# A change to a kernel

A Trainium2 kernel in raw Bass. Each change is traced through the code before it is run; then its result is given, and at the end why.

## The inputs

From the reference program:

~~~python
D_MODEL = 1024
BATCH = 1
SEQ = 256
DEPTH = 2
N_MIXERS = 2
N_A = (DEPTH + 1) // 2
N_B = DEPTH // 2
D_RNN = D_MODEL
RG_BLOCKS = 4
RG_BLOCK = D_RNN // RG_BLOCKS
RG_CONV = 4
RG_C = 8.0
GLA_HEADS = 4
GLA_DK = D_MODEL // 2 // GLA_HEADS
GLA_DV = D_MODEL // GLA_HEADS
GLA_RANK = 16
GLA_TAU = 16.0
GLA_CHUNK = 64
GLA_QK = GLA_HEADS * GLA_DK
GLA_IN = 2 * GLA_QK + 2 * D_MODEL + GLA_RANK
D_FF = ((8 * D_MODEL // 3 + 127) // 128) * 128
FFN_CONV = 3
EPS = 1e-6
DEPTH_2 = 4
N_MIXERS_2 = 3
HEAD_DIM = 64
N_HEADS = D_MODEL // HEAD_DIM
MIX_WIDTH = N_HEADS * HEAD_DIM
ROT_DIM = HEAD_DIM // 4
ROPE_THETA = 500000.0
Q_BLOCK = 128
IDX_HEADS = 8
IDX_DIM = 64
IDX_ROT = IDX_DIM // 4
TOPK_MAX = 256
DSA_BLOCK = 32
FOX_HEADS = N_HEADS
MLA_HEADS = N_HEADS
MLA_NOPE = 64
MLA_ROPE = 32
MLA_V = 64
Q_LORA = 384
KV_LORA = 256
D_FF_2 = 2816
ALPHA = (2.0 * DEPTH_2) ** 0.25
BETA = (8.0 * DEPTH_2) ** -0.25
LN_EPS = 1e-5
RMS_EPS = 1e-6
N_DSA = (DEPTH_2 + 2) // 3
def setup_inputs(seed=0):
    out = dict(first_inputs(seed))
    for name, value in second_inputs(seed + 1).items():
        if name != "x":
            out[name + "_2"] = value
    return out
def setup_inputs(seed=0):
    import zlib
    import numpy as np
    out = dict(_drawn_inputs(seed))
    spreads = {}
    factors = {'ffn_conv_b': 5.353,
     'rg_conv_b': 3.688,
     'rg_ba': 8.0,
     'rg_bx': 8.0,
     'gla_b_alpha': 8.0,
     'mla_q_norm_g_2': 8.0,
     'mla_kv_norm_g_2': 8.0}
    for name, (base, spread) in spreads.items():
        noise = np.random.default_rng([zlib.crc32(name.encode()), seed]).standard_normal(out[name].shape)
        drawn = base * np.exp(spread * noise) if base else spread * noise
        out[name] = __import__('jax').numpy.asarray(drawn.astype(out[name].dtype))
    for name, factor in factors.items():
        out[name] = (out[name] * factor).astype(out[name].dtype)
    return out
~~~

## The kernel

This version passes the check below. Parts that the changes do not touch are left out, as marked.

~~~python
from contextlib import ExitStack
import numpy as np
import concourse.bass as bass
from concourse import mybir
F32 = mybir.dt.float32
F32R = mybir.dt.float32r
I32 = mybir.dt.int32
ALU = mybir.AluOpType
ACT = mybir.ActivationFunctionType
AXX = mybir.AxisListType.X
P = 128
D = 1024
# ... lines 13 to 22 left out
def offsets(items):
    at, out = 0, {}
# ... lines 25 to 69 left out
UNITS = stage_units()
FIRST = [sum(len(s) for s in UNITS[:n]) for n in range(len(UNITS) + 1)]
NU = FIRST[-1]
class Events:
    def __init__(self):
        self.count, self.at, self.final = {}, {}, False
    def up(self, sem, *names, by=1):
        n = self.count[sem.num] = self.count.get(sem.num, 0) + by
        for name in names:
            assert not self.final or self.at[name] == (sem, n), name
            self.at[name] = (sem, n)
        return sem, by
    def on(self, *name):
        return self.at[name] if self.final else self.at.get(name, (None, 0))
    def now(self, sem):
        return sem, self.count.get(sem.num, 0)
class Blank:
    def then_inc(self, sem, by):
        return self
# ... lines 89 to 93 left out
class Queue:
    def __init__(self, e):
        self.e, self.seen = e, {}
    def wait_ge(self, sem, value):
        if value and value > self.seen.get(sem.num, 0):
            self.seen[sem.num] = value
            self.e.wait_ge(sem, value)
def background():
    pieces, taken = {}, {}
# ... lines 103 to 106 left out
    after = [FIRST[1] + 6 + 3 * i + j for i in range(8) for j in (0, 0, 0, 0, 2, 2)]
    after += [FIRST[3] + 3 + 3 * i for i in range(8)]
    for n, h in enumerate(after, 24):
        pieces.setdefault(h, []).append(n)
        if n >= 72:
            loads.setdefault(FIRST[3] + 4 if n < 75 else after[n - 27] + 6, []).append(n)
        v, half = 2 + n // 8, n // 4 % 2
        if n % 4 == 3 and v not in (8, 9, 10):
            if n >= 72:
                sums.setdefault(h + 2, []).append((v, half))
            elif (h - FIRST[1]) % 3:
                sums.setdefault(h + 2, []).append((v, half))
                taken.setdefault(h + 3, []).append((v, half))
# ... lines 120 to 126 stand in the diff
    return pieces, sums, taken, loads, 24 + len(after)
def program(nc, W, A2, xin, pvd, cnd, normg, adab, lng, lnb, glag, out):
    ctx = ExitStack()
    with ctx:
        def sb(name, shape, dt=F32):
            return ctx.enter_context(nc.sbuf_tensor(name, shape, dt))
        def sem(name):
            return ctx.enter_context(nc.semaphore(name))
# ... lines 135 to 165 left out
        acc = ctx.enter_context(nc.psum_tensor("acc", [P, 4, 512], F32))
        cbs = ctx.enter_context(nc.psum_tensor("cb", [P, 2, 512], F32))
        cb = [cbs[:, i, :] for i in range(2)]
        mbs = ctx.enter_context(nc.psum_tensor("mb", [P, 2, 512], F32))
        mb = [mbs[:, i, :] for i in range(2)]
        s_mm, s_hi, s_lo = sem("s_mm"), sem("s_hi"), sem("s_lo")
        s_ac, s_dv, s_po = sem("s_ac"), sem("s_dv"), sem("s_po")
# ... lines 173 to 176 left out
        s_pv, s_c0, s_c1, s_cm, s_adr, s_x, s_gl, s_out = (
            sem(f"s_{n}") for n in ("pv", "c0", "c1", "cm", "adr", "x", "gl", "out"))
        ev = Events()
        up, on, now = ev.up, ev.on, ev.now
# ... lines 181 to 197 left out
        def c3(ap, a):
            return ap.rearrange("p (a b) -> p a b", a=a)
        def arena(*sizes):
            at, outs = 0, []
            for n in sizes:
                outs.append(AR[:, at:at + n])
                at += n
            return outs
        def acc_t(t):
            return acc[:, 2 * t:2 * t + 2, :].rearrange("p a b -> p (a b)")
# ... lines 208 to 211 left out
        pieces, sums, taken, loads, npieces = background()
# ... lines 213 to 228 left out
        def psum(bank):
            kind, i = bank
            return acc[:, i, :] if kind == "acc" else cb[i] if kind == "cb" else mb[i]
# ... lines 232 to 234 left out
        def view(key):
            return psum(where[key])
        rg_xc, rg_rr, rg_ig, rg_aa = (c3(v, 8) for v in arena(2048, 2048, 2048, 2048))
        rg_conv = [cb[j % 2] for j in range(4)]
# ... lines 239 to 247 stand in the diff
        LEVELS = (128, 64, 32, 16, 8, 4, 2, 1)
        def score_tiles(b):
            return [(0, 1)] if b == 128 else [(0, 0), (1, 1)]
        def halves(ap, b):
            return ap.rearrange("p (n two b) -> p n two b", two=2, b=b)
        d_q, d_k, d_ix, d_kd, d_qT, d_kT, d_wk, d_scr = arena(2048, 2048, 1168, 256, 2048, 2048, 512, 3072)
# ... lines 254 to 257 left out
        f_q, f_k, f_c, f_l, f_e, f_cq, f_scr, f_p = arena(2048, 2048, 256, 256, 256, 32, 2048, 6144)
# ... lines 259 to 271 left out
        f_PT, at = [], 0
        for t, _ in by_head:
# ... lines 274 to 298 left out
        def tail(name):
            S, W, T = (lambda *a: [("step", i) for i in a]), (lambda *a: [("weigh", i) for i in a]), lambda t, g: [("turn", t, g)]
# ... lines 301 to 303 left out
            if name == "mla":
                return (W(0, 1, 2, 3) + S(9) + W(4, 5, 6, 7) + T(0, 0) + T(0, 1),
                        S(10) + S(11) + S(12) + W(8, 9) + S(13) + S(14) + W(10, 11) + S(15) + W(12, 13) + T(1, 0) + S(17)
                        + W(14, 15) + T(1, 1))
            return (S(11) + W(4, 5, 6, 7) + T(0, 0) + T(0, 1),
                    S(12) + S(13) + W(8, 9) + S(14) + S(15) + W(10, 11) + S(17) + W(12, 13) + T(1, 0) + W(14, 15) + T(1, 1))
# ... lines 310 to 316 stand in the diff
                ring[kind] ^= kind == "cb" or block[0] >= FIRST[4]
                return kind, i
            def claim(at, key):
                if at in held:
                    q.wait_ge(*on("free", held[at]))
                held[at], where[key] = key, at
                return psum(at)
            def unit():
                h = block[0]
                block[0] += 1
                q.wait_ge(*on("hi", h))
                q.wait_ge(*on("lo", h))
                return h, whi[h % NH], wlo[h % NH]
# ... lines 330 to 332 left out
            def turn(b, t):
                src = turned_from(b)
                for half in range(2):
                    to = claim(("acc", 2 * t + half), ("turn", b, t, half))
                    q.wait_ge(*(on("normed", b, t, half) if b == 0 else on("normed", b, t)))
                    for j in range(4):
# ... lines 339 to 346 stand in the diff
            def hook(h):
                for v, half in sums.get(h, ()):
                    vector_sum(v, half)
            def chan(key, at, b, beside=None, every=0):
                h, wh, wl = unit()
                to = claim(at, key)
# ... lines 353 to 410 left out
            def rows_units(kss, lh, ll, ready, key, first=False, last=False, width=1024, between=None, beside=None,
# ... lines 412 to 417 left out
                for t in range(2):
                    tk = slice(t * 128, t * 128 + 128)
# ... lines 420 to 467 left out
            def ffn(n):
# ... lines 469 to 471 left out
                for t in range(2):
                    tk = slice(t * 128, t * 128 + 128)
# ... lines 474 to 533 left out
            def rglru(n):
# ... lines 535 to 553 left out
                for i in range(2):
                    held["acc", i], held["cb", i] = ("input", 0), ("input", 1)
                hook(h0)
                hook(h1)
                for j in range(4):
                    chan(("gel", j), ("acc", 3 - j % 2), n)
                def ready(t, k):
                    q.wait_ge(*on("yh", k // 2))
                    q.wait_ge(*on("yl", k // 2))
                out_units(n, lambda k: rg_xh[:, k, :], lambda k: rg_xl[:, k, :], ready)
            def gla(n):
                h, wh, wl = unit()
# ... lines 566 to 571 stand in the diff
                        turned_ready(n, t, k // 4)
                        for m, (a, y) in enumerate(((wh, hTh), (wh, hTl), (wl, hTh))):
                            ins = pe.matmul(to[:, tk], a[:, k * 128:k * 128 + 128], y[:, k, tk],
                                            start=k == 0 and m == 0, stop=k == 7 and m == 2)
                ins.then_inc(*up(s_mm, ("full", ("za",))))
                for hp in range(2):
                    to = claim(bank("cb"), ("zp", hp))
                    q.wait_ge(*on("zh"))
                    q.wait_ge(*on("zl"))
                    for j in range(2):
                        w = slice(1024 + (2 * hp + j) * 128, 1024 + (2 * hp + j) * 128 + 128)
                        for m, (a, y) in enumerate(((wh, g_zh), (wh, g_zl), (wl, g_zh))):
# ... lines 584 to 596 stand in the diff
                            ins = pe.matmul(to[:, hd * 128:hd * 128 + 128], a4[:, hd, tk * 128:tk * 128 + 128],
                                            b4[:, hd, tq * 128:tq * 128 + 128], start=True, stop=True)
                        ins.then_inc(*up(s_mm, ("full", ("sc", b, tk))))
# ... lines 600 to 607 stand in the diff
                        q.wait_ge(*on("attn"))
                        q.wait_ge(*on("gv", 1))
                        for j in range(2):
                            hd = 2 * hp + j
                            for kt in range(t + 1):
                                lhs = g_AT4[:, t, hd, :] if kt == t else g_AO3[:, hd, :]
# ... lines 614 to 619 stand in the diff
                    for j in range(4):
                        i = 4 * half + j
                        ins = pe.transpose(to[:, j * 128:j * 128 + 128], z[:, t, i * 128:i * 128 + 128], ident)
                    ins.then_inc(*up(s_mm, ("full", ("gy", t, half))))
                def beside_rows():
# ... lines 625 to 639 stand in the diff
            def scores_of(name, parts, kind, ready):
                to = [claim(bank(kind), (name, "s", i)) for i in parts]
                for i in parts:
                    ready(i)
# ... lines 644 to 665 left out
            def turn_share(name, i):
# ... lines 667 to 669 left out
                q.wait_ge(*on(name, "exp", i))
# ... lines 671 to 673 left out
            def weigh(name, i):
                t, h0 = order[name][i]
                g = h0 // 8
                at, key = ("acc", 2 * t + g), (name, "o", t, g)
# ... lines 678 to 694 left out
            def step(name, s, kind, ready):
                scores, turns = steps(name)[s]
# ... lines 697 to 919 left out
            for u in range(0, NADA, 2):
                q.wait_ge(*on("raw", u))
                for k in (u, u + 1):
                    for half in range(2):
                        c0 = (k % 2) * 1024 + half * 512
# ... lines 925 to 945 left out
        def scalar_program(q):
            ac = q.e
# ... lines 948 to 960 left out
            def copy(to, src, *names, scale=1.0):
                ac.activation(to, src, ACT.Copy, scale=scale).then_inc(*up(s_ac, *names))
# ... lines 963 to 968 left out
            def norm(b, t):
                _, _, scale = mods[b]
# ... lines 971 to 1017 left out
            def unit(h):
                highs(h + NH)
# ... lines 1020 to 1024 left out
            def ffn(n):
# ... lines 1026 to 1040 left out
                def taps(p, i, key, to):
                    w, bias = "fw%d" % (n // 2), "fb%d" % (n // 2)
                    c0 = (22 if i else 0) + 2 * p
# ... lines 1044 to 1076 left out
                        taps(1, 0, ("up", n, 1, 0), tmp(0, 1))
# ... lines 1078 to 1083 left out
                        taps(p, 0, ("up", n, p, 0), tmp(0, p % 2))
# ... lines 1085 to 1098 left out
                        taps(p, 1, ("up", n, p, 1), tmp(2, p % 2))
# ... lines 1100 to 1112 left out
            def rglru(n):
# ... lines 1114 to 1116 left out
                for j in range(4):
# ... lines 1118 to 1120 left out
                    for i in range(2):
                        c = 2 * j + i
                        ac.activation(rg_xc[:, c, :], p3[:, i, :], ACT.Identity, bias=pvc("rgb", c),
                                      scale=pvc("rgw", 24 + c)).then_inc(*up(s_ac, ("rgtap", j, i)))
# ... lines 1125 to 1129 left out
                for g in range(4):
                    for w2, bias in enumerate(("ba", "bx")):
                        key = ("gate", g, w2)
                        q.wait_ge(*on("full", key))
                        for jc in range(2):
                            c = 2 * g + jc
                            src = view(key)[:, jc * 256:jc * 256 + 256]
                            dst = src if w2 else rg_rr[:, c, :]
                            names = [("in", g) if w2 else ("free", key)] if jc else []
                            ac.activation(dst, src, ACT.Sigmoid, bias=pvc(bias, c)).then_inc(*up(s_ac, *names))
# ... lines 1140 to 1142 left out
                for hf in range(2):
                    for c in range(4 * hf, 4 * hf + 4):
                        ac.activation(rg_aa[:, c, :], rg_rr[:, c, :], ACT.Exp, scale=nsp[:, c:c + 1]).then_inc(*up(s_ac))
                    q.wait_ge(*on("gated", 2 + hf))
                    q.wait_ge(*on("xl", 3))
                    for c in range(4 * hf, 4 * hf + 4):
                        ac.activation(rg_in[hf][:, c % 4, :], rg_rr[:, c, :], ACT.Tanh, scale=sp4[:, c:c + 1]).then_inc(
# ... lines 1150 to 1154 left out
                for hf in range(2):
                    ac.activation(rg_in[hf], rg_in[hf], ACT.Sqrt).then_inc(*up(s_ac, ("rgroot", hf)))
# ... lines 1157 to 1160 left out
                for j in range(4):
# ... lines 1162 to 1169 left out
                    ac.activation(sj, c3(view(("gel", j)), 2) if j > 1 else sj, ACT.Gelu_apprx_tanh).then_inc(
# ... lines 1171 to 1180 left out
            def gla(n):
                h = FIRST[n]
                second(n)
                q.wait_ge(*on("full", ("za",)))
                copy(g_zh, view(("za",))[:, 0:256], ("zh",))
                q.wait_ge(*on("full", ("zp", 1)))
                unit(h)
                q.wait_ge(*on("zmin"))
# ... lines 1189 to 1202 stand in the diff
                    ac.activation(halves(g_EE, b)[:, :, 1, :], halves(S, b)[:, :, 1, :], ACT.Exp, scale=1.0 / 16).then_inc(
# ... lines 1204 to 1211 stand in the diff
                            q.wait_ge(*on("full", (("gv",), t)))
                            copy(g_v3[:, t, :], acc_t(t), ("gv", t), ("free", (("gv",), t)))
                    unit(h + 5 + i)
                    if i < 7:
# ... lines 1216 to 1226 stand in the diff
                        key = ("go", t, hp)
                        q.wait_ge(*on("full", key))
                        for j in range(2):
                            hd = 2 * hp + j
                            ac.activation(z[:, t, hd * 256:hd * 256 + 256], view(key)[:, j * 256:j * 256 + 256], ACT.Square,
                                          accum_out=ss[:, hd:hd + 1]).then_inc(*up(s_ac, *([("gsq", t)] if hd == 3 else [])))
                    q.wait_ge(*now(s_ac))
                    ac.activation(rs, ss, ACT.Sqrt, bias=ep6, scale=1.0 / 256).then_inc(*up(s_ac, ("groot", t)))
# ... lines 1235 to 1239 left out
            def exps(name, i):
# ... lines 1241 to 1245 left out
                for j in range(2):
                    at = 16 * t + h0 + 2 * j
                    ac.activation(s3[:, j, :], s3[:, j, :], ACT.Exp, bias=nm[:, j:j + 1], accum_out=rs[:, at:at + 1]).then_inc(
# ... lines 1249 to 1269 left out
            def dsa(n, name):
# ... lines 1271 to 1280 left out
                def index(*heads):
                    for hd in heads:
                        q.wait_ge(*on("full", (name, "i", hd)))
                        to = view((name, "i", hd))[:, 0:384]
                        ac.activation(to, to, ACT.Relu, scale=0.125).then_inc(*up(s_ac, (name, "relu", hd)))
# ... lines 1286 to 1327 left out
            def fox(n, name):
# ... lines 1329 to 1335 left out
                ac.activation(f_l, fb, ACT.Identity, bias=pvc("fox")).then_inc(*up(s_ac))
                ac.activation(fb, fb, ACT.Identity, bias=pvc("fox")).then_inc(*up(s_ac, ("flogit",)))
                q.wait_ge(*on("fmin"))
                ac.activation(f_e, f_e, ACT.Exp).then_inc(*up(s_ac))
# ... lines 1340 to 1344 left out
                def qk_out(j, m):
                    key = ("fqk", m, j)
                    q.wait_ge(*on("full", key))
                    copy(c3((f_q, f_k)[m], 8)[:, 2 * j:2 * j + 2, :], c3(view(key), 2), ("fqk", m, j), ("free", key),
                         scale=1.0 if m else 0.125)
# ... lines 1350 to 1372 left out
            def mla(n, name):
                h = FIRST[n]
                second(n)
                def squares(t):
# ... lines 1377 to 1382 left out
                    ac.activation(small(f"mr{t}", 2), ssq, ACT.Sqrt, bias=ep6).then_inc(*up(s_ac, ("mroot", t)))
# ... lines 1384 to 1428 left out
            ac.activation(c8, pvc("c", 0, 8), ACT.Silu).then_inc(*up(s_ac, ("cact",)))
            e1 = small("lp1", 8)
            q.wait_ge(*on("lam"))
            ac.activation(e1, e1, ACT.Exp).then_inc(*up(s_ac, ("elam",)))
# ... lines 1433 to 1446 left out
        def vector_program(q):
            dv = q.e
            def chain():
                q.wait_ge(*now(s_dv))
            def vector_half(v, half):
                key = ("vec", v, half)
                sl = slice(half * 512, half * 512 + 512)
                dst, src, role = mod_row(v)[:, sl], view(key), v % 3
                q.wait_ge(*on("full", key))
                names = [("free", key)] + ([("mod", v)] if half else [])
                if role == 0:
                    dv.tensor_copy(dst, src).then_inc(*up(s_dv, *names))
                    return
                q.wait_ge(*on("row", row_of[v]))
                if role == 1:
                    dv.scalar_tensor_tensor(out=dst, in0=src, scalar=1.0, in1=dst, op0=ALU.add, op1=ALU.mult).then_inc(
                        *up(s_dv, *names))
                else:
                    dv.tensor_tensor(dst, src, dst, ALU.mult).then_inc(*up(s_dv, *names))
            def piece(n):
# ... lines 1467 to 1469 left out
                for k in (k0, k0 + 1):
                    src, names = rows_of(n)[:, k % 2, :], [("pieceused", n)] if k % 2 else []
                    chain()
                    if k == 0:
# ... lines 1474 to 1477 left out
                        dv.scalar_tensor_tensor(out=to[0:24, :], in0=adr, scalar=ident[0:24, i:i + 1], in1=to[0:24, :],
                                                op0=ALU.mult, op1=ALU.add).then_inc(*up(s_dv))
                    elif k < 7:
                        dv.scalar_tensor_tensor(out=to, in0=src, scalar=c8[:, k:k + 1], in1=to, op0=ALU.mult,
                                                op1=ALU.add).then_inc(*up(s_dv, *names))
# ... lines 1483 to 1490 stand in the diff
                for v, half in taken.get(h, ()):
                    vector_half(v, half)
                for n in pieces.get(h, ()):
                    piece(n)
            def unit(h):
                hook(h)
            def gated(b, t):
                gate = mods[b][0]
                yt = acc_t(t)
# ... lines 1500 to 1503 left out
            def norm(b, t):
                gate, shift, scale = mods[b]
# ... lines 1506 to 1508 left out
                if gate is not None:
# ... lines 1510 to 1514 left out
                    dv.scalar_tensor_tensor(out=xt, in0=yt, scalar=s, in1=xt, op0=ALU.mult, op1=ALU.add).then_inc(
# ... lines 1516 to 1518 left out
                if scale is not None:
                    q.wait_ge(*on("x", b, t))
                    q.wait_ge(*on("mod", scale))
                    q.wait_ge(*on("mod", shift))
                    dv.tensor_tensor(zt, xt, mod_row(scale), ALU.mult).then_inc(*up(s_dv, *freed(scale)))
# ... lines 1524 to 1526 left out
                    dv.scalar_tensor_tensor(out=zt, in0=zt, scalar=s, in1=mod_row(shift), op0=ALU.mult,
                                            op1=ALU.add).then_inc(*up(s_dv, ("normed", b, t)))
            def first_norm(t):
# ... lines 1530 to 1533 left out
                for half in range(2):
# ... lines 1535 to 1542 left out
                    dv.tensor_tensor(z[:, t, sl], z[:, t, sl], mod_row(0)[:, sl], ALU.add).then_inc(
                        *up(s_dv, ("normed", 0, t, half), *([("normed", 0, t)] if half else [])))
            def layer_norm(b, t):
# ... lines 1546 to 1558 left out
                dv.scalar_tensor_tensor(out=yt, in0=zt, scalar=nm, in1=gb[r % 2][:, :], op0=ALU.add, op1=ALU.mult).then_inc(
# ... lines 1560 to 1564 left out
                dv.scalar_tensor_tensor(out=xt, in0=yt, scalar=s, in1=gb[(r + 1) % 2][:, :], op0=ALU.mult,
                                        op1=ALU.add).then_inc(
                    *up(s_dv, ("x", b, t), ("normed", b, t),
                        *([("rowfree", r + 1)] if t else []), *([("free", (("sum", b - 1), t))] if stays else [])))
            def low_of(dst, src, high, *names):
                dv.tensor_tensor(dst, src, high.bitcast(F32), ALU.subtract).then_inc(*up(s_dv, *names))
# ... lines 1571 to 1602 left out
            def ffn(n):
# ... lines 1604 to 1614 left out
                def taps(p, i, key, to):
                    w = "fw%d" % (n // 2)
                    c0 = (22 if i else 0) + 2 * p
# ... lines 1618 to 1663 left out
                        taps(p, 0, ("up", n, p, 0), tmp(0, p % 2))
# ... lines 1665 to 1670 left out
                        taps(p, 1, ("up", n, p, 1), tmp(2, p % 2))
# ... lines 1672 to 1681 left out
            def softplus():
# ... lines 1683 to 1687 left out
                dv.tensor_scalar(s1, e1, 2.0, None, ALU.add).then_inc(*up(s_dv))
# ... lines 1689 to 1696 left out
                for n in (15, 13, 11, 9, 7, 5, 3):
                    chain()
                    dv.scalar_tensor_tensor(out=e1, in0=e1, scalar=1.0 / n, in1=s2, op0=ALU.add, op1=ALU.mult).then_inc(*up(s_dv))
                chain()
                dv.scalar_tensor_tensor(out=e1, in0=e1, scalar=1.0, in1=s1, op0=ALU.add, op1=ALU.mult).then_inc(*up(s_dv))
# ... lines 1702 to 1704 left out
                dv.scalar_tensor_tensor(out=e1, in0=e1, scalar=2.0, in1=s2, op0=ALU.mult, op1=ALU.add).then_inc(*up(s_dv))
# ... lines 1706 to 1708 left out
            def rglru(n):
# ... lines 1710 to 1715 left out
                for j in range(4):
# ... lines 1717 to 1719 left out
                    for sh in (1, 2, 3):
# ... lines 1721 to 1723 left out
                        for i in range(2):
# ... lines 1725 to 1730 left out
                            dv.scalar_tensor_tensor(out=(o3 if sh == 3 else rg_xc[:, 2 * j:2 * j + 2, :])[:, i, sh:256], in0=src,
                                                    scalar=w, in1=rg_xc[:, c, sh:256], op0=ALU.mult, op1=ALU.add).then_inc(
# ... lines 1733 to 1752 left out
                for hf in range(2):
# ... lines 1754 to 1760 left out
                    for c in range(4):
                        dv.tensor_tensor_scan(rg_in[hf][:, c, :], rg_aa[:, 4 * hf + c, :], rg_in[hf][:, c, :], 0.0,
                                              ALU.mult, ALU.add).then_inc(*up(s_dv))
# ... lines 1764 to 1769 left out
                    for j in (2 * hf, 2 * hf + 1):
                        sj, si = slice(2 * j, 2 * j + 2), slice(j % 2 * 2, j % 2 * 2 + 2)
# ... lines 1772 to 1775 left out
                        vector_half(3, 1)
                some(4)
                vector_half(4, 0)
                some(2)
# ... lines 1780 to 1786 stand in the diff
                for hp in range(2):
                    key = ("zp", hp)
                    q.wait_ge(*on("full", key))
                    for j in range(2):
                        hd = 2 * hp + j
                        dv.tensor_scalar(g_PP[:, hd * 256:hd * 256 + 256], view(key)[:, j * 256:j * 256 + 256], pvc("bal", hd),
                                         None, ALU.add).then_inc(*up(s_dv, *([("free", key)] if j else [])))
                chain()
# ... lines 1795 to 1800 stand in the diff
                def decays(b):
                    count = 512 // b
                    if 1 < b < 64:
                        q.wait_ge(*on("exp", 2 * b))
                        q.wait_ge(*on("decayed", 2 * b))
                        S4 = halves(g_PP, b)
                        mid = S4[:, :, 0:1, b - 1:b].broadcast_to([P, count, 2, b])
# ... lines 1808 to 1829 stand in the diff
                        q.wait_ge(*on("gqk", j))
                    if b < 128:
                        for tk, _ in score_tiles(2 * b):
                            q.wait_ge(*on("full", ("sc", 2 * b, tk)))
                    dv.tensor_tensor(halves(g_QK, b)[:, :, 1, :], halves(g_q, b)[:, :, 1, :], halves(g_EE, b)[:, :, 1, :],
                                     ALU.mult).then_inc(*up(s_dv))
                    dv.tensor_tensor(halves(g_QK, b)[:, :, 0, :], halves(g_k, b)[:, :, 0, :], halves(g_EE, b)[:, :, 0, :],
                                     ALU.mult).then_inc(*up(s_dv, ("decayed", b)))
                def keep_scores(b):
                    for tk, tq in score_tiles(b):
                        key = ("sc", b, tk)
                        q.wait_ge(*on("full", key))
                        if b == 128:
                            dv.tensor_copy(g_AO, view(key)).then_inc(*up(s_dv, ("free", key)))
                        else:
                            li = {64: 0, 32: 1, 16: 2, 8: 3, 4: 4, 2: 5, 1: 6, 0: 7}[b]
                            mask = c3(cst("lvl"), 8)[:, li:li + 1, :].broadcast_to([P, 4, 128]).bitcast(I32)
                            q.wait_ge(*on("c1"))
                            chain()
                            dv.copy_predicated(g_AT4[:, tk, :, :], mask, c3(view(key), 4)).then_inc(
# ... lines 1850 to 1868 stand in the diff
                    q.wait_ge(*on("groot", t))
                    dv.reciprocal(rs, rs).then_inc(*up(s_dv))
                    chain()
                    for hd in range(4):
                        key, j = ("go", t, hd // 2), hd % 2
                        hs = slice(hd * 256, hd * 256 + 256)
                        dv.scalar_tensor_tensor(out=z[:, t, hs], in0=view(key)[:, j * 256:j * 256 + 256], scalar=rs[:, hd:hd + 1],
                                                in1=g_rt[t][:, hs], op0=ALU.mult, op1=ALU.mult).then_inc(
# ... lines 1877 to 1884 left out
            def biased(name, i):
# ... lines 1886 to 1893 left out
                if name == "fox":
                    for j in range(2):
                        hd = h0 + 2 * j
                        dv.scalar_tensor_tensor(out=s3[:, j, :], in0=p3[:, j, :], scalar=f_cq3[:, t, hd:hd + 1],
                                                in1=masks[name][:, t, 0:nk], op0=ALU.add, op1=ALU.add).then_inc(
                            *up(s_dv, *([("free", key)] if j else [])))
                else:
                    dv.scalar_tensor_tensor(out=s3, in0=p3, scalar=(96.0 if name == "mla" else 64.0) ** -0.5,
                                            in1=masks[name][:, t:t + 1, 0:nk].broadcast_to([P, 2, nk]), op0=ALU.mult,
                                            op1=ALU.add).then_inc(*up(s_dv, ("free", key)))
# ... lines 1904 to 1915 left out
            def step(name, s):
                scores, turns = steps(name)[s]
# ... lines 1918 to 1947 left out
            def copy_out(key, name, t, i0, cnt, dst):
                q.wait_ge(*on("full", (key, t, i0)))
                src = view((key, t, i0))[0:dst.shape[0], 0:cnt * 128]
                dv.tensor_copy(dst[:, i0:i0 + cnt, t * 128:t * 128 + 128], c3(src, cnt)).then_inc(
                    *up(s_dv, (*name, t, i0), ("free", (key, t, i0))))
            def rope(x4, t, half, cos, sin, T, outs, *names):
# ... lines 1954 to 1961 left out
                dv.tensor_tensor(outs[0], x4[:, :, 0, :], T4[:, :, 1, :], ALU.subtract).then_inc(*up(s_dv))
                dv.tensor_tensor(outs[1], x4[:, :, 1, :], T4[:, :, 0, :], ALU.add).then_inc(*up(s_dv, *names))
            def dsa(n, name):
# ... lines 1965 to 1973 left out
                for t in range(2):
                    q.wait_ge(*on("full", ((name, "ix"), t)))
                    dv.tensor_scalar(wsc[:, 8 * t:8 * t + 8], acc_t(t)[:, 576:584], 8.0 ** -0.5, None, ALU.mult).then_inc(*up(s_dv))
# ... lines 1977 to 2033 left out
                dv.tensor_copy(f_cq3, c3(view(key)[:, 0:256], 2)[:, :, 0:16]).then_inc(*up(s_dv, ("free", key)))
# ... lines 2035 to 2038 left out
            def mla(n, name):
                turned(n, 1)
                T = [m_T[:, 512 * t:512 * t + 512] for t in range(2)]
# ... lines 2042 to 2073 left out
                    dv.tensor_copy(m_qrT3[:, :, t * 128:t * 128 + 128], c3(view(key), 4)).then_inc(*up(s_dv, key, ("free", key)))
# ... lines 2075 to 2077 left out
                    dv.tensor_copy(c3(m_kT, 8)[:, 2 * g:2 * g + 2, :], c3(view(key), 2)).then_inc(*up(s_dv, key, ("free", key)))
# ... lines 2079 to 2085 left out
                dv.tensor_copy(m_krT, view(key)[:, 0:256]).then_inc(*up(s_dv, key, ("free", key)))
# ... lines 2087 to 2207 left out
        ev.final, ev.count = True, {}
# ... lines 2209 to 2211 left out
        def _(e):
            tensor_program(Queue(e))
        @block.scalar
        def _(e):
            scalar_program(Queue(e))
        @block.vector
        def _(e):
            vector_program(Queue(e))
        @block.gpsimd
        def _(e):
            pool_program(Queue(e))
        @block.sync
        def _(e):
# ... lines 2225 to 2242 left out
def lay_out(a):
    U = [("ada", v, q) for q in range(4) for v in range(2)] + [s for n in UNITS for s in n]
    W = np.zeros((len(U), P, 2048), np.float32)
# ... lines 2246 to 2249 left out
    for u, s in enumerate(U):
        k = s[0]
        w = W[u]
        if k == "ada":
            _, v, q = s
            m = a["ada_w"][v // 6, q * 256:q * 256 + 256, (v % 6) * D:(v % 6) * D + D]
            w.reshape(P, 2, D)[:] = m.reshape(2, P, D).transpose(1, 0, 2)
        elif k == "chan":
            _, name, i, c0 = s
            w.reshape(P, 8, 256)[:] = a[name][i, :, c0:c0 + 256].reshape(8, P, 256).transpose(1, 0, 2)
        elif k == "both":
            _, name, i, half = s
            m = a[name][i, 512 * half:512 * half + 512].reshape(4, P, 2 * FF).transpose(1, 0, 2)
            w.reshape(P, 4, 512)[:] = np.concatenate([m[:, :, 0:256], m[:, :, FF:FF + 256]], axis=2)
        elif k == "tok":
            _, name, i, j = s
            w.reshape(P, 2, D)[:] = a[name][i, j * 256:j * 256 + 256, :].reshape(2, P, D).transpose(1, 0, 2)
        elif k == "cols":
            _, name, i, j, c0 = s
            w.reshape(P, 2, D)[:] = a[name][i, j * 256:j * 256 + 256, c0:c0 + D].reshape(2, P, D).transpose(1, 0, 2)
        elif k == "three":
            _, name, i, j, c0, n = s
# ... lines 2272 to 2332 left out
~~~

## The check

Each version is built for the chip and then run in the instruction-level simulator with its race detector on. The run must end, and the outputs must be finite and agree with the reference within bounds. A version can fail by a data race, a semaphore race, a deadlock, NaN or inf, wrong values, a read of memory that it has not written, or a refusal by the build. The simulator fills memory that was never written with NaN and refuses most reads of bytes that still belong to an earlier tile.

## Change 1, to the kernel above

~~~diff
--- before.py
+++ after.py
@@ -120,7 +120,8 @@
             else:
                 sums.setdefault(h + 2, []).append((v, half))
                 taken.setdefault(h + 3, []).append((v, half))
-    taken[FIRST[3] - 4] = [(v, half) for v in (8, 9, 10) for half in range(2)]
+    taken[FIRST[2]] = [(v, half) for v in (8, 9) for half in range(2)]
+    taken[FIRST[3] - 4] = [(10, half) for half in range(2)]
     for h in sums:
         if not FIRST[1] <= h < FIRST[2]:
             taken[h] = sums[h]
@@ -239,9 +240,10 @@
         rg_in = [b[:, 0:2, :].rearrange("p a (b c) -> p (a b) c", b=2) for b in (acc, cbs)]
         rg_gg = c3(z[:, :, :].rearrange("p a b -> p (a b)"), 8)
         rg_xh, rg_xl = c3(ARR[:, 0:2048], 8), c3(ARR[:, 2048:4096], 8)
-        g_q, g_k, g_v, _, g_gg, g_QK, g_MS, g_AT, g_AO, g_n = arena(1024, 1024, 2048, 3072, 1024, 1024, 256, 1024, 512, 256)
+        g_q, g_k, g_v, _, g_gg, g_QK, _, g_AT, g_AO, g_n = arena(1024, 1024, 2048, 3072, 1024, 1024, 256, 1024, 512, 256)
         g_rt = [g_gg, g_QK]
         g_PP, g_EE = z[:, 1, :], z[:, 0, :]
+        g_P128, g_MS = acc_t(0), acc[:, 3, 0:256]
         g_q4, g_k4, g_v3, g_AO3 = c3(g_q, 4), c3(g_k, 4), c3(g_v, 2), c3(g_AO, 4)
         g_AT4 = g_AT.rearrange("p (t h b) -> p t h b", t=2, h=4)
         g_zh, g_zl = ARR[:, 0:256], ARR[:, 256:512]
@@ -310,7 +312,7 @@
         def tensor_program(q):
             pe = q.e
             ring = {"cb": 0, "mb": 0}
-            held = {("mb", 1): ("pieces",)}
+            held = {("mb", 1): ("pieces", 0)}
             block = [0]
             def bank(kind):
                 i = ring[kind]
@@ -339,8 +341,8 @@
                         i = 4 * half + j
                         ins = pe.transpose(to[:, j * 128:j * 128 + 128], src[:, t, i * 128:i * 128 + 128], ident)
                     ins.then_inc(*up(s_mm, ("full", ("turn", b, t, half))))
-            def vector_sum(v, half):
-                to = claim(bank("cb" if v < 2 or (v, half) in ((8, 1), (9, 0), (10, 0), (10, 1)) else "mb"), ("vec", v, half))
+            def vector_sum(v, half, at=None):
+                to = claim(at or bank("cb" if v < 2 else "mb"), ("vec", v, half))
                 q.wait_ge(*on("added", v, half))
                 ins = pe.matmul(to, ones[:, 0:128], added_in(v, half), start=True, stop=True)
                 ins.then_inc(*up(s_mm, ("full", ("vec", v, half))))
@@ -566,6 +568,10 @@
                 to = claim(bank("cb"), ("za",))
                 for t in range(2):
                     if t:
+                        for half in range(2):
+                            vector_sum(8, half, ("acc", half))
+                        for half in range(2):
+                            vector_sum(9, half, ("mb", half))
                         turn(n, 1)
                     tk = slice(t * 128, t * 128 + 128)
                     for k in range(8):
@@ -584,13 +590,16 @@
                             ins = pe.matmul(to[:, j * 256:j * 256 + 256], a[:, w], y, start=m == 0, stop=m == 2)
                     ins.then_inc(*up(s_mm, ("full", ("zp", hp)), *([("unit", h)] if hp else [])))
                 hook(h)
+                for i in (0, 1):
+                    held["acc", i] = ("sums128",)
+                held["acc", 3] = ("scanmask",)
                 for j in range(4):
                     chan(("gqk", j), bank("cb"), n)
                 lh, ll = (lambda k: hTh[:, k, :]), (lambda k: hTl[:, k, :])
-                def scores(b):
+                def scores(i, b):
                     a4, b4 = (c3(g_QK, 4), c3(g_QK, 4)) if b else (g_k4, g_q4)
                     for tk, tq in score_tiles(b):
-                        to = claim(bank("mb" if tk == tq == 0 else "cb"), ("sc", b, tk))
+                        to = claim(("mb", i % 2) if tk == tq == 0 else bank("cb"), ("sc", b, tk))
                         if b:
                             q.wait_ge(*on("decayed", b))
                         for hd in range(4):
@@ -600,8 +609,8 @@
                 for i, b in enumerate(LEVELS):
                     j = i % 4
                     rows_unit((2 * j, 2 * j + 1), lh, ll, lambda t, k: None, ("gv" if i < 4 else "gr",), j == 0, j == 3)
-                    scores(b)
-                scores(0)
+                    scores(i, b)
+                scores(8, 0)
                 for t in range(2):
                     for hp in range(2):
                         to = claim(("acc", 2 + hp) if t else bank("cb"), ("go", t, hp))
@@ -614,6 +623,7 @@
                                 ins = pe.matmul(to[:, j * 256:j * 256 + 256], lhs, g_v3[:, kt, hd * 256:hd * 256 + 256],
                                                 start=kt == 0, stop=kt == t)
                         ins.then_inc(*up(s_mm, ("full", ("go", t, hp))))
+                vector_sum(10, 0, ("mb", 0))
                 def turn_result(t, half):
                     to = claim(("acc", 2 + half) if t else bank("cb"), ("gy", t, half))
                     q.wait_ge(*on("gz", t))
@@ -625,15 +635,13 @@
                     for half in range(2):
                         turn_result(1, half)
                         yield
-                    for v in (8, 9, 10):
-                        for half in range(2):
-                            vector_sum(v, half)
-                            yield
                 def ready(t, k):
                     q.wait_ge(*on("gyh", t, k // 4))
                     q.wait_ge(*on("gyl", t, k // 4))
                 turn_result(0, 0)
                 turn_result(0, 1)
+                vector_sum(10, 1, ("mb", 1))
+                held["mb", 1] = ("pieces", 1)
                 beside = beside_rows()
                 rows_units([(2 * j, 2 * j + 1) for j in range(4)], lh, ll, ready, ("sum", n), first=True, last=True,
                            beside=beside, after=12, every=4, at_half=beside, early=[(8, lambda: turn(n + 1, 0))])
@@ -1189,14 +1197,8 @@
                 ac.activation(g_EE, g_EE, ACT.Exp).then_inc(*up(s_ac))
                 q.wait_ge(*now(s_ac))
                 ac.activation(g_EE, g_EE, ACT.Ln, bias=ones[:, 0:1]).then_inc(*up(s_ac, ("zln",)))
-                for j in range(4):
-                    key = ("gqk", j)
-                    q.wait_ge(*on("full", key))
-                    unit(h + 1 + j)
-                    dst = (g_q4 if j < 2 else g_k4)[:, 2 * (j % 2):2 * (j % 2) + 2, :]
-                    copy(dst, c3(view(key), 2), ("gqk", j), ("free", key), scale=128.0 ** -0.5 if j < 2 else 1.0)
                 def decays(b):
-                    S = g_EE if 1 < b < 64 else g_PP if b > 1 else g_gg
+                    S = {128: g_P128, 64: g_PP, 1: g_gg}.get(b, g_EE)
                     q.wait_ge(*on("scan", b))
                     if b < 128:
                         q.wait_ge(*on("decayed", 2 * b))
@@ -1204,8 +1206,16 @@
                         *up(s_ac))
                     q.wait_ge(*on("span", b))
                     ac.activation(halves(g_EE, b)[:, :, 0, :], halves(g_EE, b)[:, :, 0, :], ACT.Exp,
-                                  scale=(-1.0 if 1 < b < 64 else 1.0) / 16).then_inc(*up(s_ac, ("exp", b)))
-                decays(128)
+                                  scale=(-1.0 if 1 < b < 64 or b == 128 else 1.0) / 16).then_inc(
+                        *up(s_ac, ("exp", b), *([("free", ("sums128",))] if b == 128 else [])))
+                for j in range(4):
+                    key = ("gqk", j)
+                    q.wait_ge(*on("full", key))
+                    unit(h + 1 + j)
+                    dst = (g_q4 if j < 2 else g_k4)[:, 2 * (j % 2):2 * (j % 2) + 2, :]
+                    copy(dst, c3(view(key), 2), ("gqk", j), ("free", key), scale=128.0 ** -0.5 if j < 2 else 1.0)
+                    if j == 1:
+                        decays(128)
                 for i, b in enumerate(LEVELS):
                     if i == 3:
                         for t in range(2):
@@ -1216,11 +1226,7 @@
                         decays(LEVELS[i + 1])
                 for t in range(2):
                     q.wait_ge(*on("full", (("gr",), t)))
-                    q.wait_ge(*on("decayed", 1))
-                    q.wait_ge(*on("exp", 1))
-                    if t:
-                        q.wait_ge(*on("full", ("sc", 1, 1)))
-                    ac.activation(g_rt[t], acc_t(t), ACT.Silu).then_inc(*up(s_ac, ("gsilu", t), ("free", (("gr",), t))))
+                    ac.activation(acc_t(t), acc_t(t), ACT.Silu).then_inc(*up(s_ac, ("gsilu", t)))
                 for t in range(2):
                     ss, rs = small(f"gss{t}", 4), small(f"grs{t}", 4)
                     for hp in range(2):
@@ -1483,8 +1489,8 @@
                     else:
                         if v > 2 and v not in (8, 9, 10):
                             q.wait_ge(*on("full", ("vec", v - 1 if v < 8 else 7, half)))
-                        if n == npieces - 1:
-                            names = names + [("free", ("pieces",))]
+                        if n in (71, npieces - 1):
+                            names = names + [("free", ("pieces", int(n > 71)))]
                         dv.scalar_tensor_tensor(out=added_in(v, half), in0=src, scalar=c8[:, k:k + 1], in1=to, op0=ALU.mult,
                                                 op1=ALU.add).then_inc(*up(s_dv, ("added", v, half), *names))
             def hook(h):
@@ -1780,7 +1786,6 @@
             def gla(n):
                 h = FIRST[n]
                 turned(n, 1)
-                dv.memset(g_MS, 1.0).then_inc(*up(s_dv))
                 dv.memset(g_AT, 0.0).then_inc(*up(s_dv))
                 q.wait_ge(*on("zh"))
                 low_of(g_zl, view(("za",))[:, 0:256], g_zh, ("zl",), ("free", ("za",)))
@@ -1795,6 +1800,7 @@
                 dv.scalar_tensor_tensor(out=g_EE, in0=g_PP, scalar=-1.0, in1=g_PP, op0=ALU.mult, op1=ALU.min).then_inc(
                     *up(s_dv, ("zmin",)))
                 unit(h)
+                dv.memset(g_MS, 1.0).then_inc(*up(s_dv))
                 q.wait_ge(*on("zln"))
                 dv.scalar_tensor_tensor(out=g_gg, in0=g_PP, scalar=0.0, in1=g_EE, op0=ALU.min, op1=ALU.subtract).then_inc(
                     *up(s_dv))
@@ -1808,22 +1814,29 @@
                         chain()
                         dv.tensor_tensor(halves(g_EE, b), S4, mid, ALU.subtract).then_inc(*up(s_dv, ("scan", b), ("span", b)))
                         return
-                    if b > 1:
-                        chain()
-                        dv.memset(g_MS.rearrange("p (n b) -> p n b", b=b)[:, :, 0:1], 0.0).then_inc(*up(s_dv))
-                        if b < 128:
-                            q.wait_ge(*on("exp", 2 * b))
-                        chain()
+                    S = g_PP if b > 1 else g_gg
+                    if b < 128:
+                        q.wait_ge(*on("exp", 2 * b))
+                    if b == 1:
+                        ev.at["scan", b] = ev.at["scan", 64]
+                    chain()
+                    if b == 128:
                         for hd in range(4):
-                            hs = slice(hd * 256, hd * 256 + 256)
-                            dv.tensor_tensor_scan(g_PP[:, hs], g_MS, g_gg[:, hs], 0.0, ALU.mult, ALU.add).then_inc(
-                                *up(s_dv, *([("scan", b)] if hd == 3 else [])))
-                    else:
-                        ev.at["scan", b] = ev.at["scan", 64]
-                    S = g_PP if b > 1 else g_gg
-                    chain()
+                            c0, mid = hd * 256, g_P128[:, hd * 256 + 127:hd * 256 + 128]
+                            dv.tensor_scalar(g_EE[:, c0:c0 + 128], g_P128[:, c0:c0 + 128], mid, None, ALU.subtract).then_inc(
+                                *up(s_dv, *([("span", b)] if hd == 3 else [])))
+                        return
                     dv.tensor_tensor(halves(g_EE, b)[:, :, 0, :], halves(S, b)[:, :, 0, b - 1:b].broadcast_to([P, count, b]),
                                      halves(S, b)[:, :, 0, :], ALU.subtract).then_inc(*up(s_dv, ("span", b)))
+                def scans(b):
+                    to = g_P128 if b == 128 else g_PP
+                    chain()
+                    dv.memset(g_MS.rearrange("p (n b) -> p n b", b=b)[:, :, 0:1], 0.0).then_inc(*up(s_dv))
+                    chain()
+                    for hd in range(4):
+                        hs = slice(hd * 256, hd * 256 + 256)
+                        names = ([("scan", b)] + ([("free", ("scanmask",))] if b == 64 else [])) if hd == 3 else []
+                        dv.tensor_tensor_scan(to[:, hs], g_MS, g_gg[:, hs], 0.0, ALU.mult, ALU.add).then_inc(*up(s_dv, *names))
                 def decayed(b):
                     q.wait_ge(*on("exp", b))
                     for j in range(4):
@@ -1850,19 +1863,26 @@
                                 *up(s_dv, ("free", key), *([("attn",)] if b == 0 and tk else [])))
                 for j in range(4):
                     unit(h + 1 + j)
+                def gates(t):
+                    q.wait_ge(*on("gsilu", t))
+                    q.wait_ge(*on("gn"))
+                    dv.tensor_tensor(c3(g_rt[t], 4), c3(acc_t(t), 4), g_n.unsqueeze(1).broadcast_to([P, 4, 256]),
+                                     ALU.mult).then_inc(*up(s_dv, ("free", (("gr",), t))))
+                scans(128)
                 decays(128)
+                scans(64)
+                decayed(128)
                 for i, b in enumerate(LEVELS):
-                    decayed(b)
                     unit(h + 5 + i)
                     if i < 7:
                         decays(LEVELS[i + 1])
+                        decayed(LEVELS[i + 1])
+                    else:
+                        chain()
+                        gates(0)
                     keep_scores(b)
                 keep_scores(0)
-                for t in range(2):
-                    q.wait_ge(*on("gsilu", t))
-                    q.wait_ge(*on("gn"))
-                    dv.tensor_tensor(c3(g_rt[t], 4), c3(g_rt[t], 4), g_n.unsqueeze(1).broadcast_to([P, 4, 256]),
-                                     ALU.mult).then_inc(*up(s_dv))
+                gates(1)
                 chain()
                 for t in range(2):
                     rs = small(f"grs{t}", 4)
~~~

### Trace

1. Hunks in order.
- `background`: `vector_half` for v = 8, 9 moves to `taken[FIRST[2]]`; v = 10 stays at `FIRST[3] - 4`.
- Arena: the `g_MS` slot becomes `_`. New PSUM views: `g_P128 = acc_t(0)` (acc banks 0, 1) and `g_MS = acc[:, 3, 0:256]`.
- `held` key for mb 1 becomes `("pieces", 0)`; `vector_sum` takes an explicit bank `at`.
- PE `gla`: sums of v = 8 into acc 0, 1 and v = 9 into mb 0, 1 before `turn(n, 1)`; `held` for acc 0, 1 set to `("sums128",)`, acc 3 to `("scanmask",)`; `scores(i, b)` uses mb `i % 2`; `vector_sum(10, 0)` into mb 0, `vector_sum(10, 1)` into mb 1; `held["mb", 1] = ("pieces", 1)`.
- ACT `gla`: `decays` picks `g_P128` for b = 128, sign -1 for b = 128, raises free of `sums128`; `decays(128)` moves inside the gqk loop at j = 1; Silu runs in place on `acc_t(t)`, three waits removed.
- DVE `piece`: two free events, at n = 71 and n = `npieces - 1`.
- DVE `gla`: memset of `g_MS` moves after `unit(h)`; new `scans(b)`; `decays(128)` by `tensor_scalar`; new `gates(t)`; new call order.

2. Operand legality of the scan. `tensor_tensor_scan(to[:, hs], g_MS, g_gg[:, hs], ...)` has one PSUM tensor input (`g_MS`), one SBUF input (`g_gg`), an fp32 output in PSUM for b = 128. The Trainium skill, page "PSUM — Partial Sum Buffer", allows VectorE one tensor input from PSUM and does not count pointer scalars. `tensor_scalar(g_EE[...], g_P128[:, c0:c0 + 128], mid, ...)` has one PSUM tensor and one PSUM pointer, so it is within that rule. `gates` reads `acc_t(t)` from PSUM and `g_n` from SBUF. All PSUM writes are 4-byte.

3. Values at b = 128. `scans(128)` zeroes `g_MS` columns 0 and 128, so `g_P128` holds sums restarting every 128. Old span: mid minus S, with scale +1/16. New span: `S - mid` with mid at column `hd * 256 + 127`, scale -1/16. The products are equal. The upper half reads `g_P128` with +1/16 as before. `scans(64)` zeroes columns 0, 64, 128, 192 and writes `g_PP`; levels 32 to 2 read `g_PP`. Arithmetic is unchanged.

4. Ownership of acc 0, 1. PE `claim(("acc", half))` for v = 8 waits for the free of the earlier holder, the turn of t = 0. That free comes from lines left out. `vector_half(8, half)` runs on DVE at `unit(h)` with h = `FIRST[n]`, reading acc 0, 1 after `on("full", key)`. The scans later write the same banks on DVE after `chain()` in `scans`, so the reads are complete. PE's next claim of acc 0, 1 (the gv `rows_unit`) waits on `sums128`, raised by ACT's second exp, after DVE's span reads (`on("span", b)`). ACT's first exp reads `g_P128` after `on("scan", 128)`.

5. Does ACT's first exp overlap DVE in banks 0, 1? ACT waits only on `("scan", 128)` for `activation(halves(g_EE, b)[:, :, 1, :], halves(S, b)[:, :, 1, :], ...)`, reading acc 0, 1. DVE after the scans runs `chain()` and four `tensor_scalar` reads of `g_P128[:, c0:c0 + 128]` in the same banks, all 128 partitions. No wait orders ACT's read against these DVE reads. The PSUM page states that ScalarE-read with VectorE-read in one bank and quadrant collides, disjoint columns included. In time, ACT reaches `decays(128)` only after gqk j = 0, 1 are full and copied, while DVE passes the `unit` hooks first. The pair is unordered by semaphores; whether the detector flags a read-read pair depends on the simulator.

6. Ownership of acc 3 for `g_MS`. `turn(n, 1)` claims acc 2, 3. Readers: `turned(n, 1)` on DVE at the top of `gla`, and ACT's `second(n)`, both left out. The memset of `g_MS` follows `q.wait_ge(*on("zh"))`, and `zh` is raised by ACT after `second(n)`. DVE's own reads come before the `chain()` ahead of zmin. The memset is ordered behind both. `scans(128)` opens with `chain()`. PE's claim of acc 3 waits on `scanmask`, raised by the last scan of b = 64.

7. Does the `g_PP` write in `scans(64)` lose the old wait `on("exp", 128)`? At b = 128 ACT now reads `g_P128`, not `g_PP`. Earlier `g_PP` readers are DVE's zmin and `g_gg` ops, covered by `chain()`. The wait is not needed.

8. Deadlock check of the front. DVE `scans(128)` needs `zln` (ACT, early) and the hooks h+1..h+4, whose content for this stage is only `taken`. ACT at j = 1 waits on scan and span 128, which need nothing from gqk j = 2, 3. PE gqk j = 3 needs cb freed by copy j = 1, issued before `decays(128)`. PE v = 9 into mb 1 waits free `("pieces", 0)` from piece 71, whose hook lies in stage 1: `FIRST[1] + 6 + 21 + 2`. `len(after)` = 56, so npieces = 80 and n = 79 raises `("pieces", 1)`. No cycle on the printed lines.

9. Score banks. DVE order per i: `decays(L[i+1])`, `decayed(L[i+1])`, `keep_scores(L[i])`. `decayed(b)` waits for full of `("sc", 2b)` before overwriting `g_QK`. PE `scores(i + 1)` tile (0,0) uses the other mb bank, freed from i = 2 on by `keep_scores(L[i-1])`. Tile (1,1) alternates cb. i = 1 claims mb 1 held by `("vec", 9, 1)`, freed at `unit(h)`. i = 0 has tile (0,1) in cb. `scores(8, 0)` claims mb 0, freed by `keep_scores(2)`. No cycle.

10. `gates(0)` writes `g_rt[0] = g_gg`. Readers of `g_gg`: DVE scans and span for b = 1 (covered by `chain()`), ACT exp for b = 1 (covered: `decayed(1)` waited `on("exp", 1)`). `gates(1)` writes `g_QK`, read by PE scores of b = 1; `keep_scores(1)` waited full of `("sc", 1, 0)` and `("sc", 1, 1)`. Silu in place on acc: gates waits `gsilu`. PE go at t = 1 claims acc 2, 3 after `free (("gr",), 1)`, raised by `gates(1)`, which needs no go result.

11. v = 10. `vector_sum(10, 0)` claims mb 0 after `keep_scores(0)`; `vector_sum(10, 1)` claims mb 1 after `("sc", 1, 0)` is free. `held["mb", 1]` is then overwritten with `("pieces", 1)`, raised at n = 79, later on DVE than `vector_half(10, 1)` at `FIRST[3] - 4`. Pieces 72 onward appear to accumulate in mb 1; those lines are left out, as is whether `mod_row(8)` with its `row` load, and `mod_row(9)`, are free as early as `FIRST[2]`.

12. Weighing. No certain fault in values, legality or wait cycles follows from the printed lines. The riskiest new access is ACT's read of `g_P128` in acc 0, 1 beside DVE's `tensor_scalar` reads of the same banks, with only `on("scan", 128)` in front and no wait on span. By the bank rule in step 5 this pair is unordered on every schedule, so a PSUM bank conflict is the forecast, with a pass as the next likeliest result if read-read pairs are not flagged.

Verdict before the run: it fails with a data race (chance of passing: 45 in 100).

### Result

The version failed with a data race.

~~~text
PsumBankConflict: PSUM bank conflict (core 0): Activation READ(acc) and the earlier DVE READ(acc) both use PSUM bank 0, partitions 0-31, and nothing orders them: the earlier instruction is DVE instruction #440 and engine Activation is only synchronized with DVE instructions through #438.
Prior Instruction I-19928 : DVE TensorScalarPtr out=[dt.float32@z_set+256:[[2048, 128], [1, 128]]] in=[dt.float32@acc_set+256:[[2048, 128], [1, 128]], dt.float32@acc_set+383:[[2048, 128], [1, 1]]] op0=AluOpType.subtract reverse0=False op1=AluOpType.bypass reverse1=False apply_transpose=False is_tensor_scalar_addr=False is_scalar_tensor_tensor=False is_tensor_tensor_scan=False negate_second_output=False  update:S[s_dv]++1
Current Instruction I-16626 : ACT Activation wait:S[s_dv]>=438 out=[dt.float32@z_set+128:[[2048, 128], [256, 4], [1, 128]]] in=[dt.float32@acc_set+128:[[2048, 128], [256, 4], [1, 128]], 0, 0.0625, 0] func=ActivationFunctionType.Exp  update:S[s_ac]++1
~~~

## Trying a fix

Step 5 found it: DVE #440 is the `tensor_scalar` of hd = 1 (scalar at acc+383), I-16626 is ACT's first exp, and its wait on s_dv 438 is `("scan", 128)`. At b = 128 that exp must wait for `("span", 128)`; other levels read SBUF.

~~~diff
--- before.py
+++ after.py
@@ -1200,5 +1200,5 @@
                 def decays(b):
                     S = {128: g_P128, 64: g_PP, 1: g_gg}.get(b, g_EE)
-                    q.wait_ge(*on("scan", b))
+                    q.wait_ge(*on("span" if b == 128 else "scan", b))
                     if b < 128:
                         q.wait_ge(*on("decayed", 2 * b))
~~~

The span event comes from the last of the four `tensor_scalar` reads, so ACT touches acc banks 0 and 1 only after DVE has left them, and `scans(64)` then uses bank 3 and SBUF. Those reads need nothing from ACT after `zln`, so no cycle arises. PE stays behind `sums128`. The remaining risk is a second fault in left-out lines, such as the early rows of v = 8 and 9; a pass is likelier. Chance of passing: 82 in 100.

The patched version passed the check.

The run confirms the cure: the Exp at b = 128 no longer starts beside the `tensor_scalar` reads of the same banks, and nothing behind it failed in the simulator; the patched version was not run on a chip. The patch gives up only the overlap of that Exp with those reads, which the bank rule forbids where they share a bank. The rest of the change stays, and other levels keep their wait.

## Why change 1 failed

The deciding rule is in the Trainium skill, page "PSUM — Partial Sum Buffer": two engines may not access one bank and quadrant at once, read against read and disjoint columns included. Before the change `S` was `g_PP` in SBUF, where that rule does not apply.

On a chip the fault would appear when the two streams overlap: that page reports `PSUM_COLLISION`, status 1004 and mostly wrong data for colliding readers. How often they overlap was not measured.

The trace in hindsight. Step 5 decided it, and the result settles its doubt: the detector flags read-read pairs in a bank.

The printed `after` bears out the counts in step 8: 56 entries, 80 pieces, and piece 71 at `FIRST[1] + 29`. What that step says of the hooks h+1 to h+4 rests in part on left-out lines, among them the hooks of the first 24 pieces and the length of stage 1.

Steps 4, 6 and 11 also rested on left-out lines. The patched version keeps those parts of the change and passes the simulator, which settles those doubts for the check only.

To carry over. When a buffer that ScalarE and VectorE both read moves from SBUF into PSUM, check that a semaphore orders every pair of their accesses to the same bank and quadrant, reads included. A wait on the producer alone leaves the other engine's later reads unordered.
